# A change to a kernel

A Trainium2 kernel in Tile for eight cores. Each change is traced through the code before it is run; then its result is given, and at the end why.

## The inputs

From the reference program:

~~~python
D_MODEL = 1024
BATCH = 1
SEQ = 256
DEPTH = 1
MIX_WIDTH = D_MODEL
HEAD_DIM = 64
ATTN_WIDTH = MIX_WIDTH // 2
N_ATTN_HEADS = ATTN_WIDTH // HEAD_DIM
CONV_WIDTH = MIX_WIDTH - ATTN_WIDTH
CONV_GROUPS = 8
CONV_KERNEL = 31
MOBA_BLOCK = 256
MOBA_TOPK = 3
Q_CHUNK = 32
N_BUCKETS = 32
MAX_DISTANCE = 1024
FFN_HIDDEN = 2816
FFN_CONV = 3
EPS = 1e-6
NEG = -1e30
kernel_name = "hymba_moba_conformer_convffn_adaln"
_drawn_inputs = setup_float32
def setup_float32(seed: int = 0) -> dict:
    key = jax.random.key(0)
    ks = jax.random.split(key, 20)
    D, F = D_MODEL, FFN_HIDDEN
    n_in = 3 * ATTN_WIDTH + 2 * CONV_WIDTH
    nrm = jax.random.normal
    f32 = jnp.float32
    return {
        "x": nrm(ks[0], (BATCH, SEQ, D), f32),
        "c": nrm(ks[1], (BATCH, D), f32),
        "rel_bias": 0.5 * nrm(ks[2], (N_ATTN_HEADS, N_BUCKETS), f32),
        "ada_w": 0.5 * D ** -0.5 * nrm(ks[3], (DEPTH, D, 6 * D), f32),
        "ada_b": 0.02 * nrm(ks[4], (DEPTH, 6 * D), f32),
        "norm1_g": 1.0 + 0.05 * nrm(ks[5], (DEPTH, D), f32),
        "w_in": D ** -0.5 * nrm(ks[6], (DEPTH, D, n_in), f32),
        "q_norm_g": 1.0 + 0.05 * nrm(ks[7], (DEPTH, HEAD_DIM), f32),
        "k_norm_g": 1.0 + 0.05 * nrm(ks[8], (DEPTH, HEAD_DIM), f32),
        "conv_dw_w": CONV_KERNEL ** -0.5 * nrm(ks[9], (DEPTH, CONV_KERNEL, CONV_WIDTH), f32),
        "conv_dw_b": 0.02 * nrm(ks[10], (DEPTH, CONV_WIDTH), f32),
        "conv_norm_g": 1.0 + 0.05 * nrm(ks[11], (DEPTH, CONV_WIDTH), f32),
        "conv_norm_b": 0.02 * nrm(ks[12], (DEPTH, CONV_WIDTH), f32),
        "w_out": MIX_WIDTH ** -0.5 * nrm(ks[13], (DEPTH, MIX_WIDTH, D), f32),
        "norm2_g": 1.0 + 0.05 * nrm(ks[14], (DEPTH, D), f32),
        "w_up": D ** -0.5 * nrm(ks[15], (DEPTH, D, 2 * F), f32),
        "ffn_dw_w": FFN_CONV ** -0.5 * nrm(ks[16], (DEPTH, FFN_CONV, 2 * F), f32),
        "ffn_dw_b": 0.02 * nrm(ks[17], (DEPTH, 2 * F), f32),
        "w_down": F ** -0.5 * nrm(ks[18], (DEPTH, F, D), f32),
    }
def setup_float32(seed=0):
    import zlib
    import numpy as np
    out = dict(_drawn_inputs(seed))
    spreads = {}
    factors = {'rel_bias': 2.933,
     'ada_b': 2.775,
     'norm1_g': 6.585,
     'q_norm_g': 8.0,
     'k_norm_g': 8.0,
     'conv_dw_b': 8.0,
     'conv_norm_g': 7.189,
     'conv_norm_b': 29.733,
     'norm2_g': 3.757,
     'ffn_dw_b': 8.0}
    for name, (base, spread) in spreads.items():
        noise = np.random.default_rng([zlib.crc32(name.encode()), seed]).standard_normal(out[name].shape)
        drawn = base * np.exp(spread * noise) if base else spread * noise
        out[name] = __import__('jax').numpy.asarray(drawn.astype(out[name].dtype))
    for name, factor in factors.items():
        out[name] = (out[name] * factor).astype(out[name].dtype)
    return out
def setup_inputs():
    return {k: jnp.asarray(v).astype(jnp.bfloat16) for k, v in setup_float32(0).items()}
~~~

## The kernel

This version passes the check below.

~~~python
import numpy as np
import concourse.bass as bass
from concourse import mybir
AF = mybir.ActivationFunctionType
ALU = mybir.AluOpType
AX = mybir.AxisListType
BF = mybir.dt.bfloat16
FH = mybir.dt.float16
F32 = mybir.dt.float32
ALL8 = ("core_a", "core_b", "hbm")
BUCKET_STARTS = [0, 1, 2, 3, 4, 5, 6, 7, 8, 9, 10, 11, 12, 13, 14, 15, 16, 21, 27, 35, 46, 59, 77, 99, 128, 166, 216]
EPS = 1e-6
def input_shard_spec():
    return {
        "c": (None, ALL8),
        "rel_bias": (ALL8, None),
        "ada_w": (None, ALL8, None),
        "conv_dw_w": (None, None, ALL8),
        "conv_dw_b": (None, ALL8),
        "conv_norm_g": (None, ALL8),
        "conv_norm_b": (None, ALL8),
        "w_out": (None, None, ALL8),
        "w_down": (None, None, ALL8),
    }
def _onehot():
    import ml_dtypes
    oh = np.zeros((33, 384), np.float32)
    starts = np.array(BUCKET_STARTS)
    for j in range(384):
        d = j - 127
        oh[int(np.searchsorted(starts, d, side="right")) - 1 if d >= 0 else 32, j] = 1.0
    return oh.astype(ml_dtypes.bfloat16)
def _eye():
    import ml_dtypes
    return np.eye(128, dtype=np.float32).astype(ml_dtypes.bfloat16)
def kernel(tc, ins, outs):
    nc = tc.nc
    out = outs[0]
    V, S, G, T, SP = nc.vector, nc.scalar, nc.gpsimd, nc.tensor, nc.sync
    pid = SP.partition_id()
    oh_dram = nc.inline_tensor(_onehot(), name="t5_onehot")
    rank_dram = nc.inline_tensor(np.repeat(np.eye(8, dtype=np.float32)[:, None, :], 128, axis=1), name="rank_onehot")
    eye_dram = nc.inline_tensor(_eye(), name="eye128")
    ET = mybir.EngineType
    with tc.sbuf_pool(name="sb", bufs=1) as sb, tc.psum_pool(name="ps", bufs=1) as pp, tc.tile_pool(name="dr", bufs=1, space=bass.MemoryType.DRAM) as dr:
        with tc.manual_schedule(engines={ET.PE, ET.Activation, ET.DVE, ET.Pool, ET.SP}):
            body(tc, ins, out, V, S, G, T, SP, pid, sb, pp, dr, oh_dram, rank_dram, eye_dram)
def body(tc, ins, out, V, S, G, T, SP, pid, sb, pp, dr, oh_dram, rank_dram, eye_dram):
    def st(shape, dt, name):
        return sb.tile(shape, dt, name=name)
    def mm(name):
        return pp.tile([128, 512], F32, name=name, tag="mm", bufs=6)
    def sm(name):
        return pp.tile([128, 512], F32, name=name, tag="sm", bufs=2)
    def after(inst, *earlier):
        for e in earlier:
            tc.add_manual_dep(inst.ins, e.ins.name, mybir.DependencyInfo(mybir.DependencyClass.Sync, mybir.DependencyReason.DATA), reason="order")
        return inst
    c_t = st([128, 1], BF, "c_t")
    ada = st([128, 6144], BF, "ada")
    x_t = st([128, 2, 1024], BF, "x_t")
    eyeb = st([128, 128], BF, "eyeb")
    win = st([128, 8, 5, 64], BF, "win")
    stg1 = st([56, 128], BF, "stg1")
    stgA = st([16, 128], BF, "stgA")
    stgB = st([128, 128], BF, "stgB")
    stg3 = st([128, 736], BF, "stg3")
    oh = st([33, 384], BF, "oh")
    relc = st([33, 1], BF, "relc")
    rk = st([128, 8], F32, "rk")
    xo = st([128, 2, 128], BF, "xo")
    wout = st([128, 8, 128], BF, "wout")
    wupf = st([128, 5664], BF, "wup")
    wup = wupf[:, 0:5632].rearrange("p (k j n) -> p k j n", k=8, j=2)
    wdn = st([128, 3, 8, 128], BF, "wdn")
    m1s = st([128, 16], F32, "m1s")
    m1r = st([128, 8, 16], F32, "m1r")
    m2s = st([128, 32], F32, "m2s")
    m2r = st([128, 8, 32], F32, "m2r")
    ys = st([128, 256], BF, "ys")
    yr = st([128, 8, 256], BF, "yr")
    zs = st([128, 256], BF, "zs")
    zr = st([128, 8, 256], BF, "zr")
    qs = st([128, 2], F32, "qs")
    qr = st([128, 8, 2], F32, "qr")
    PT = ((0, 128), (128, 128))
    hr = [[st([128, (8, 8, 6)[i], 128], BF, f"hr{a}{i}") for i in range(3)] for a in range(2)]
    fs = [st([128, 128], BF, f"fs{a}") for a in range(2)]
    fr = [st([128, 8, 128], BF, f"fr{a}") for a in range(2)]
    onef = st([128, 384], FH, "onef")
    V.memset(onef[:], 1.0)
    V.memset(relc[32:33, :], -1e30)
    V.memset(stgA[0:1, 0:64], 0.0)
    V.memset(stgB[:], 0.0)
    V.memset(stg3[:], 0.0)
    SP.dma_start(out=ada[:, 0:1024], in_=ins["ada_w"][0, :, 0:1024])
    S.dma_start(out=c_t[:], in_=ins["c"][0].rearrange("(p o) -> p o", o=1))
    S.preload_act_table_set("natural_log_exp_and_others")
    SP.dma_start(out=ada[:, 1024:2048], in_=ins["ada_w"][0, :, 1024:2048])
    S.dma_start(out=x_t[:, 0, :], in_=ins["x"][0, 0:128, :])
    SP.dma_start(out=x_t[:, 1, :], in_=ins["x"][0, 128:256, :])
    wi = ins["w_in"][0].rearrange("(k p) (j n) -> p k j n", p=128, j=5)[:, :, :, bass.ds(pid * 64, 64)]
    S.dma_start(out=eyeb[:], in_=eye_dram[:])
    S.dma_start(out=stg1[0:48, :], in_=ins["ada_b"][0].rearrange("(r f) -> r f", f=128))
    SP.dma_start(out=win[:, :, 2, :], in_=wi[:, :, 1, :])
    SP.dma_start(out=stgB[5:13, :], in_=ins["norm2_g"][0].rearrange("(r f) -> r f", f=128))
    SP.dma_start(out=stgB[4:5, 64:128], in_=ins["conv_norm_b"][:])
    G.dma_start(out=stg1[48:56, :], in_=ins["norm1_g"][0].rearrange("(r f) -> r f", f=128))
    G.dma_start(out=oh[:], in_=oh_dram[:])
    G.dma_start(out=relc[0:32, :], in_=ins["rel_bias"][0].rearrange("(p o) -> p o", o=1))
    G.dma_start(out=stgA[0:1, 64:128], in_=ins["conv_dw_w"][0, 0:1, :])
    G.dma_start(out=stgA[1:16, :].rearrange("s (two c) -> s two c", two=2), in_=ins["conv_dw_w"][0, 1:31, :].rearrange("(s two) c -> s two c", two=2))
    fpar = st([128, 6, 4], F32, "fpar")
    mhalf = st([128, 2], F32, "mhalf")
    G.memset(fpar[:], 0.0)
    G.memset(mhalf[:], -0.5)
    o64 = st([128, 128], BF, "o64")
    csq = st([128, 256], BF, "csq")
    qk = st([128, 2, 256], FH, "qk")
    keK = st([128, 256], BF, "keK")
    keQ = st([128, 256], BF, "keQ")
    cvb = st([128, 1], FH, "cvb")
    v_t = st([128, 2, 128], BF, "v_t")
    yn = st([128, 2, 128], BF, "yn")
    cw = st([128, 16, 128], FH, "cw")
    bd = st([128, 128], BF, "bd")
    oneb = st([128, 128], BF, "oneb")
    ok1 = st([128, 1], BF, "ok1")
    epst = st([128, 1], F32, "epst")
    ainp = st([128, 288], FH, "ainp")
    V.memset(epst[:], EPS)
    V.memset(oneb[:], 1.0)
    V.memset(o64[:], 1.0 / 64)
    V.memset(csq[0:64, :], 0.0)
    V.memset(qk[64:128, :, :], 0.0)
    V.memset(cvb[0:64, :], 0.0)
    V.memset(v_t[:, :, 64:128], 1.0)
    V.memset(yn[:, :, 64:128], 0.0)
    V.memset(cw[:, :, 0:64], 0.0)
    V.memset(ok1[:], 1.0 / 1024)
    V.memset(keK[64:128, :], 0.0)
    V.memset(keQ[0:64, :], 0.0)
    V.memset(ainp[:, 0:32], 0.0)
    G.memset(wupf[:, 5632:5664], 0.0)
    V.memset(bd[:], 0.0)
    V.memset(bd[0:64, 0:64], 1.0 / 64)
    V.memset(bd[64:128, 64:128], 1.0 / 64)
    def warm(n, w=256, p=None):
        p = mm("warm") if p is None else p
        for _ in range(n):
            T.matmul(p[:, 0:w], lhsT=onef[:, 0:128], rhs=onef[:, 0:w], start=True, stop=True)
    with tc.collective(
        replica_groups=[list(range(8))],
        shared_outs=[m1r[:], m2r[:], yr[:], zr[:], qr[:], *[t[:] for h in hr for t in h], *[t[:] for t in fr]],
        sems=19,
    ) as cc:
        sems = cc.sems
        def send(dst, src, i):
            n = cc.remote_dma_broadcast_einops(dst, src, remote_sem=sems[i], repeat="R p f -> S p R f")
            cc.wait_inc(sems[i], n, acquire=[dst])
        ce = st([128, 1], F32, "ce")
        cs = st([128, 1], FH, "cs")
        S.activation(ce[:], c_t[:], AF.Exp, scale=-1.0)
        V.tensor_scalar(out=ce[:], in0=ce[:], scalar1=1.0, scalar2=None, op0=ALU.add)
        V.reciprocal(ce[:], ce[:])
        V.tensor_tensor(out=cs[:], in0=c_t[:], in1=ce[:], op=ALU.mult)
        warm(14)
        psm = sm("psm")
        for i in range(16):
            T.matmul(psm[:, i:i + 1], lhsT=ada[:, i * 128:(i + 1) * 128], rhs=cs[:], start=True, stop=True)
        warm(6)
        m1 = V.tensor_copy(m1s[:], psm[:, 0:16])
        send(m1r[:], m1s[:], 0)
        after(SP.dma_start(out=win[:, :, 3, :], in_=wi[:, :, 4, :]), m1)
        SP.dma_start(out=win[:, :, 0, :], in_=wi[:, :, 3, :])
        SP.dma_start(out=win[:, :, 1, :], in_=wi[:, :, 0, :])
        G.dma_start(out=stgB[0:1, 64:128], in_=ins["q_norm_g"][:])
        G.dma_start(out=stgB[1:2, 0:64], in_=ins["k_norm_g"][:])
        G.dma_start(out=stgB[2:3, 64:128], in_=ins["conv_dw_b"][:])
        G.dma_start(out=stgB[3:4, 64:128], in_=ins["conv_norm_g"][:])
        ps4 = sm("ps4")
        T.matmul(ps4[:, 0:384], lhsT=relc[:, 0:1].broadcast_to([33, 128]), rhs=oh[:], start=True, stop=True)
        par = st([128, 56], F32, "par")
        hpA = st([128, 16], BF, "hpA")
        cenf = st([128, 128], FH, "cenf")
        cen = cenf[:, 64:128]
        G.memset(cenf[:, 0:64], 0.0)
        ps1 = sm("ps1")
        T.matmul(ps1[:, 64:80], lhsT=stgA[:], rhs=eyeb[0:16, 0:16], start=True, stop=True)
        T.matmul(ps1[:, 0:56], lhsT=stg1[:], rhs=eyeb[0:56, 0:56], start=True, stop=True)
        warm(10)
        sq = st([128, 2, 512], BF, "sq")
        sv = st([128, 2, 512], BF, "sv")
        ss = st([128, 2, 2], F32, "ss")
        rx = st([128, 2], F32, "rx")
        dgx = st([128, 2, 128], FH, "dgx")
        for a in range(2):
            S.activation(sq[:, a, :], x_t[:, a, 0:512], AF.Square, accum_out=ss[:, 0, a:a + 1])
            V.scalar_tensor_tensor(out=sv[:, a, :], in0=x_t[:, a, 512:1024], scalar=1.0, in1=x_t[:, a, 512:1024], op0=ALU.mult, op1=ALU.mult, accum_out=ss[:, 1, a:a + 1])
        tb = st([128, 384], BF, "tb")
        S.activation(tb[:], ps4[:, 0:384], AF.Copy)
        tdr = dr.tile([128 * 384], BF, name="tdr")
        SP.dma_start(out=tdr[:].rearrange("(p f) -> p f", f=384), in_=tb[:])
        SP.dma_start(out=win[:, :, 4, :], in_=wi[:, :, 2, :])
        V.tensor_tensor(out=rx[:], in0=ss[:, 0, :], in1=ss[:, 1, :], op=ALU.add)
        V.tensor_copy(par[:], ps1[:, 0:56])
        S.activation(rx[:], rx[:], AF.Ln, scale=1.0 / 1024, bias=epst[:])
        S.activation(rx[:], rx[:], AF.Exp, scale=-0.5)
        mod = st([128, 48], F32, "mod")
        s1 = st([128, 8], F32, "s1")
        V.tensor_reduce(out=mod[:, 0:16], in_=m1r[:].rearrange("p r c -> p c r"), op=ALU.add, axis=AX.X)
        for h in range(2):
            V.tensor_scalar(out=cen[h * 64:(h + 1) * 64, :], in0=eyeb[h * 64:(h + 1) * 64, h * 64:(h + 1) * 64], scalar1=-1.0 / 64, scalar2=None, op0=ALU.add)
        V.tensor_tensor(out=mod[:, 0:16], in0=mod[:, 0:16], in1=par[:, 0:16], op=ALU.add)
        V.tensor_copy(hpA[:], ps1[:, 64:80])
        V.scalar_tensor_tensor(out=s1[:], in0=mod[:, 8:16], scalar=1.0, in1=par[:, 48:56], op0=ALU.add, op1=ALU.mult)
        for a in range(2):
            V.tensor_scalar(out=dgx[:, a, :], in0=eyeb[:], scalar1=rx[:, a:a + 1], scalar2=None, op0=ALU.mult)
        G.tensor_tensor(out=cw[:, :, 64:128], in0=cen.rearrange("p (o b) -> p o b", o=1).broadcast_to([128, 16, 64]), in1=hpA[:].rearrange("p (a o) -> p a o", o=1).broadcast_to([128, 16, 64]), op=ALU.mult)
        pst = [mm(f"pst{g}") for g in range(4)]
        KO = (2, 0, 3, 1, 6, 4, 7, 5)
        for k in (2, 3, 0, 1, 6, 7, 4, 5):
            for a in range(2):
                T.matmul(pst[k // 2][:, (k % 2) * 256 + a * 128:(k % 2) * 256 + (a + 1) * 128], lhsT=x_t[:, a, k * 128:(k + 1) * 128], rhs=dgx[:, a, :], start=True, stop=True)
        xn = st([128, 8, 256], FH, "xn")
        for k in KO:
            src = pst[k // 2][:, (k % 2) * 256:(k % 2 + 1) * 256]
            if k // 2 % 2 == 0:
                V.scalar_tensor_tensor(out=xn[:, k, :], in0=src, scalar=s1[:, k:k + 1], in1=mod[:, k:k + 1].broadcast_to([128, 256]), op0=ALU.mult, op1=ALU.add)
            else:
                S.activation(xn[:, k, :], src, AF.Identity, scale=s1[:, k:k + 1], bias=mod[:, k:k + 1])
        SP.dma_start(out=ada[:, 2048:4096], in_=ins["ada_w"][0, :, 2048:4096])
        wo = ins["w_out"][0]
        SP.dma_start(out=stg3[0:3, 0:704].rearrange("k (j n) -> k j n", j=2), in_=ins["ffn_dw_w"][0].rearrange("k (j n) -> k j n", j=2)[:, :, bass.ds(pid * 352, 352)])
        SP.dma_start(out=stg3[3:4, 0:704].rearrange("k (j n) -> k j n", j=2), in_=ins["ffn_dw_b"][:].rearrange("k (j n) -> k j n", j=2)[:, :, bass.ds(pid * 352, 352)])
        biasT = st([128, 256], BF, "biasT")
        SP.dma_start(out=biasT[:], in_=tdr[127:127 + 128 * 383].rearrange("(p f) -> p f", f=383)[:, 0:256])
        SP.dma_start(out=wout[0:64, :, :].rearrange("p q n -> p (q n)"), in_=wo[0:512, :].rearrange("(p q) n -> p (q n)", q=8))
        SP.dma_start(out=ada[:, 4096:6144], in_=ins["ada_w"][0, :, 4096:6144])
        SP.dma_start(out=wout[64:128, :, :].rearrange("p q n -> p (q n)"), in_=wo[512:1024, :].rearrange("(p q) n -> p (q n)", q=8))
        SP.dma_start(out=rk[:], in_=rank_dram[bass.ds(pid, 1), :, :].rearrange("o p f -> p (o f)"))
        SP.dma_start(out=xo[:], in_=ins["x"][0].rearrange("(a p) d -> p a d", p=128)[:, :, bass.ds(pid * 128, 128)])
        wu = ins["w_up"][0].rearrange("(k p) (j n) -> p k j n", p=128, j=2)[:, :, :, bass.ds(pid * 352, 352)]
        SP.dma_start(out=wup[:, :, 1, :], in_=wu[:, :, 1, :])
        SP.dma_start(out=wup[:, 0:3, 0, :], in_=wu[:, 0:3, 0, :])
        psK, psQ = mm("psK"), mm("psQ")
        def proj(ps, lo, ks):
            for k in ks:
                T.matmul(ps[:, 0:256], lhsT=win[:, k, lo:lo + 2, :].rearrange("p a b -> p (a b)"), rhs=xn[:, k, :], start=(k == KO[0]), stop=(k == KO[7]))
        rke = st([128, 256], F32, "rke")
        e1 = st([64, 256], F32, "e1")
        H0, H1 = slice(0, 128), slice(128, 256)
        psS, psT = mm("psS"), mm("psT")
        psC = [mm("psC0"), mm("psC1")]
        hpB = st([128, 13], F32, "hpB")
        ps2 = sm("ps2")
        pm = sm("pm")
        gq = st([128, 1], F32, "gq")
        cbb = st([128, 1], F32, "cbb")
        MI = (128, 128, 96)
        for k in range(0, 8, 2):
            proj(psK, 2, KO[k:k + 2])
            if k < 6:
                proj(psQ, 0, KO[k // 2:k // 2 + 1])
        T.matmul(ps2[:, 0:13], lhsT=stgB[:], rhs=eyeb[:, 0:13], start=True, stop=True)
        V.tensor_copy(hpB[:], ps2[:, 0:13])
        V.tensor_scalar(out=gq[64:128, :], in0=hpB[64:128, 0:1], scalar1=0.125, scalar2=None, op0=ALU.mult)
        V.tensor_copy(cvb[64:128, :], hpB[64:128, 2:3])
        S.activation(keK[0:64, :], psK[0:64, 0:256], AF.Square)
        S.activation(e1[:], psK[64:128, 0:256], AF.Exp, scale=-1.0)
        for h in (H0, H1):
            V.tensor_scalar(out=e1[:, h], in0=e1[:, h], scalar1=1e30, scalar2=1.0, op0=ALU.min, op1=ALU.add)
        proj(psQ, 0, KO[3:])
        T.matmul(pm[:, 0:256], lhsT=bd[:], rhs=keK[:], start=True, stop=True)
        S.activation(keQ[64:128, :], psQ[64:128, 0:256], AF.Square)
        V.reciprocal(e1[:, H0], e1[:, H0])
        for a in range(2):
            for k in range(8):
                T.matmul(psC[1][:, 128 + a * 64:128 + (a + 1) * 64], lhsT=xn[:, k, a * 128:(a + 1) * 128], rhs=win[:, k, 4, :], start=(k == 0), stop=(k == 7))
        T.matmul(psC[0][:, 256:512], lhsT=bd[:], rhs=keQ[:], start=True, stop=True)
        for j in range(2):
            for i in range(3):
                T.matmul(ps2[:, 64 + (j * 3 + i) * 4:64 + (j * 3 + i + 1) * 4], lhsT=stg3[:, j * 352 + i * 128:j * 352 + (i + 1) * 128], rhs=eyeb[:, 0:4], start=True, stop=True)
        def mod2(js):
            for i in js:
                T.matmul(ps2[:, 32 + i:33 + i], lhsT=ada[:, 2048 + i * 128:2048 + (i + 1) * 128], rhs=cs[:], start=True, stop=True)
        mod2(range(16))
        S.activation(rke[0:64, :], pm[0:64, 0:256], AF.Ln, bias=epst[0:64, :])
        S.activation(rke[64:128, :], psC[0][64:128, 256:512], AF.Ln, bias=epst[64:128, :])
        S.activation(rke[0:64, :], rke[0:64, :], AF.Exp, scale=-0.5)
        S.activation(rke[64:128, :], rke[64:128, :], AF.Exp, scale=-0.5)
        S.activation(e1[:, H1], e1[:, H1], AF.Ln)
        S.activation(e1[:, H1], e1[:, H1], AF.Exp, scale=-1.0)
        S.activation(v_t[:, :, 0:64], psC[1][:, 128:256].rearrange("p (a b) -> p a b", a=2), AF.Copy)
        def gated(t):
            V.tensor_tensor(out=ainp[64:128, 30 + t:158 + t], in0=psQ[0:64, t:t + 128], in1=e1[:, t:t + 128], op=ALU.mult)
            V.tensor_tensor(out=ainp[0:64, 31 + t:159 + t], in0=psQ[0:64, t:t + 128], in1=e1[:, t:t + 128], op=ALU.mult)
        gated(0)
        T.matmul(psS[:, 0:128], lhsT=biasT[:, 0:128], rhs=eyeb[:], start=True, stop=False)
        T.matmul(psS[:, 128:256], lhsT=biasT[:, 128:256], rhs=eyeb[:], start=False, stop=False)
        T.matmul(psS[:, 256:384], lhsT=biasT[:, 0:128], rhs=eyeb[:], start=False, stop=False)
        T.matmul(psT[:, 0:256], lhsT=eyeb[:], rhs=biasT[:, 0:256], start=True, stop=False)
        T.matmul(psT[:, 256:384], lhsT=eyeb[:], rhs=biasT[:, 0:128], start=False, stop=False)
        V.scalar_tensor_tensor(out=qk[0:64, 0, :], in0=psK[0:64, 0:256], scalar=hpB[0:64, 1:2], in1=rke[0:64, :], op0=ALU.mult, op1=ALU.mult)
        V.scalar_tensor_tensor(out=qk[0:64, 1, :], in0=psQ[64:128, 0:256], scalar=gq[64:128, :], in1=rke[64:128, :], op0=ALU.mult, op1=ALU.mult)
        gated(128)
        def conv(h, js):
            for j in js:
                T.matmul(psC[h][:, 0:128], lhsT=cw[:, j, :], rhs=ainp[:, 2 * j + h * 128:2 * j + h * 128 + 128], start=(j == 0), stop=(j == 15))
        conv(0, range(8))
        T.matmul(ps2[:, 16:17], lhsT=cenf[:], rhs=cvb[:], start=True, stop=True)
        V.tensor_copy(cbb[64:128, :], ps2[64:128, 16:17])
        conv(0, range(8, 14))
        T.matmul(psS[:, 0:128], lhsT=qk[:, 1, 0:128], rhs=qk[:, 0, 0:128], start=False, stop=False)
        T.matmul(psS[:, 128:384], lhsT=qk[:, 1, 128:256], rhs=qk[:, 0, :], start=False, stop=True)
        T.matmul(psT[:, 0:256], lhsT=qk[:, 0, 0:128], rhs=qk[:, 1, :], start=False, stop=False)
        T.matmul(psT[:, 256:384], lhsT=qk[:, 0, 128:256], rhs=qk[:, 1, 128:256], start=False, stop=False)
        conv(0, range(14, 16))
        conv(1, range(8))
        mod2(range(16, 32))
        nm = st([128, 2], F32, "nm")
        dn = st([128, 2, 128], BF, "dn")
        crs = st([128, 128], F32, "crs")
        cz = st([128, 256], F32, "cz")
        zc = st([128, 128], F32, "zc")
        pv = sm("pv")
        pT = st([128, 384], BF, "pT")
        rv = st([128, 1], F32, "rv")
        rvh = st([128, 1], FH, "rvh")
        V.tensor_reduce(out=nm[:, 0:1], in_=psS[:, 0:128], op=ALU.max, axis=AX.X, negate=True)
        S.activation(dn[:, 0, :], eyeb[:], AF.Copy, scale=nm[:, 0:1])
        V.tensor_reduce(out=nm[:, 1:2], in_=psS[:, 128:384], op=ALU.max, axis=AX.X, negate=True)
        V.tensor_scalar(out=dn[:, 1, :], in0=eyeb[:], scalar1=nm[:, 1:2], scalar2=None, op0=ALU.mult)
        S.activation(csq[64:128, H0], psC[0][64:128, 0:128], AF.Square, bias=cbb[64:128, :])
        T.matmul(psT[:, 0:256], lhsT=oneb[:], rhs=dn[:].rearrange("p a b -> p (a b)"), start=False, stop=False)
        T.matmul(psT[:, 256:384], lhsT=oneb[:], rhs=dn[:, 1, :], start=False, stop=True)
        T.matmul(pv[:, H0], lhsT=o64[:], rhs=csq[:, H0], start=True, stop=True)
        conv(1, range(8, 16))
        pte = S.activation(pT[:], psT[:, 0:384], AF.Exp)
        S.activation(crs[64:128, :], pv[64:128, H0], AF.Ln, bias=epst[64:128, :])
        S.activation(crs[64:128, :], crs[64:128, :], AF.Exp, scale=-0.5)
        S.preload_act_table_set("silu_and_others")
        m2c = V.tensor_copy(m2s[:], ps2[:, 32:64])
        send(m2r[:], m2s[:], 3)
        after(SP.dma_start(out=wup[:, 3:6, 0, :], in_=wu[:, 3:6, 0, :]), m2c)
        after(SP.dma_start(out=wup[:, 6:8, 0, :], in_=wu[:, 6:8, 0, :]), pte)
        for i in range(3):
            V.tensor_copy(fpar[0:MI[i], i:6:3, :], ps2[0:MI[i], 64:88].rearrange("p (j c) -> p j c", c=4)[:, i:6:3, :])
        fdg = st([128, 6, 3, 128], BF, "fdg")
        def mkfdg(j):
            G.tensor_tensor(out=fdg[:, j, :, :], in0=eyeb[:].rearrange("p (o b) -> p o b", o=1).broadcast_to([128, 3, 128]), in1=fpar[:, j, 0:3].rearrange("p (a o) -> p a o", o=1).broadcast_to([128, 3, 128]), op=ALU.mult)
        mkfdg(4)
        mkfdg(5)
        V.tensor_scalar(out=zc[64:128, :], in0=psC[1][64:128, 0:128], scalar1=cbb[64:128, :], scalar2=None, op0=ALU.add)
        psY, psL = mm("psY"), mm("psL")
        T.matmul(psY[:, 0:65], lhsT=pT[:, 0:128], rhs=v_t[:, 0, 0:65], start=True, stop=True)
        T.matmul(psY[:, 65:130], lhsT=pT[:, 128:256], rhs=v_t[:, 0, 0:65], start=True, stop=False)
        T.matmul(psY[:, 65:130], lhsT=pT[:, 256:384], rhs=v_t[:, 1, 0:65], start=False, stop=True)
        rl = st([128, 2], F32, "rl")
        V.reciprocal(rl[:], psY[:, 0:130].rearrange("p (a c) -> p a c", a=2)[:, :, 64])
        V.tensor_tensor(out=csq[64:128, H1], in0=zc[64:128, :], in1=zc[64:128, :], op=ALU.mult)
        T.matmul(pv[:, 256:257], lhsT=csq[:, H1], rhs=o64[:, 0:1], start=True, stop=True)
        V.tensor_tensor(out=yn[:, :, 0:64], in0=psY[:, 0:130].rearrange("p (a c) -> p a c", a=2)[:, :, 0:64], in1=rl[:].rearrange("p (a o) -> p a o", o=1).broadcast_to([128, 2, 64]), op=ALU.mult)
        msh = st([128, 8], F32, "msh")
        sh2 = st([128, 8], FH, "sh2")
        V.tensor_reduce(out=msh[:], in_=m2r[:, :, 8:16].rearrange("p r c -> p c r"), op=ALU.add, axis=AX.X)
        V.tensor_scalar(out=rv[:], in0=pv[:, 256:257], scalar1=EPS, scalar2=None, op0=ALU.add)
        G.tensor_tensor(out=rvh[:], in0=rv[:], in1=mhalf[:, 0:1], op=ALU.pow)
        V.scalar_tensor_tensor(out=cz[64:128, H0], in0=psC[0][64:128, 0:128], scalar=cbb[64:128, :], in1=crs[64:128, :], op0=ALU.add, op1=ALU.mult)
        V.tensor_tensor(out=sh2[:], in0=msh[:], in1=par[:, 24:32], op=ALU.add)
        psx = mm("psx")
        for a in range(2):
            T.matmul(psx[:, a * 128:(a + 1) * 128], lhsT=xo[:, a, :], rhs=eyeb[:], start=True, stop=True)
        for a in range(2):
            T.matmul(psL[:, a * 128:(a + 1) * 128], lhsT=yn[:, a, :], rhs=eyeb[:], start=True, stop=True)
        psB = sm("psB")
        nB = st([128, 6], F32, "nB")
        V.memset(nB[:], 0.0)
        def shift(j, ks=range(8)):
            for k in ks:
                for i in (range(3) if k < 7 else (2, 1, 0)):
                    m = MI[i]
                    T.matmul(psB[0:m, j * 3 + i:j * 3 + i + 1], lhsT=wup[:, k, j, i * 128:i * 128 + m], rhs=sh2[:, k:k + 1], start=(k == 0 and i == 0), stop=(k == 7 and i == 0))
        warm(3)
        shift(1, range(3))
        T.matmul(pv[:, 384:512], lhsT=rvh[:, 0:1].broadcast_to([128, 128]), rhs=eyeb[:], start=True, stop=True)
        shift(1, range(3, 8))
        shift(0, range(2))
        def ysend(half, lo, n, i):
            rows = slice(half * 64, half * 64 + 64)
            k = cc.remote_dma_broadcast_einops(yr[rows, :, lo:lo + n], ys[rows, lo:lo + n], remote_sem=sems[i], repeat="R (p q) f -> S (R p) q f", sizes={"q": 8})
            cc.wait_inc(sems[i], k, acquire=[yr[rows, :, lo:lo + n]])
        V.tensor_copy(ys[0:64, :], psL[0:64, 0:256])
        ysend(0, 0, 96, 1)
        S.activation(ys[64:128, 0:96], cz[64:128, 0:96], AF.Silu, scale=hpB[64:128, 3:4], bias=hpB[64:128, 4:5])
        ysend(1, 0, 96, 2)
        ysend(0, 96, 160, 18)
        V.tensor_reduce(out=mod[:, 16:48], in_=m2r[:].rearrange("p r c -> p c r"), op=ALU.add, axis=AX.X)
        V.tensor_tensor(out=cz[64:128, H1], in0=pv[64:128, 384:512], in1=zc[64:128, :], op=ALU.mult)
        S.activation(ys[64:128, 96:256], cz[64:128, 96:256], AF.Silu, scale=hpB[64:128, 3:4], bias=hpB[64:128, 4:5])
        ysend(1, 96, 160, 14)
        mkfdg(3)
        xoT = st([128, 256], F32, "xoT")
        S.activation(xoT[:], psx[:, 0:256], AF.Copy)
        V.tensor_tensor(out=mod[:, 16:48], in0=mod[:, 16:48], in1=par[:, 16:48], op=ALU.add)
        V.scalar_tensor_tensor(out=mod[:, 32:40], in0=mod[:, 32:40], scalar=1.0, in1=hpB[:, 5:13], op0=ALU.add, op1=ALU.mult)
        gsel = st([128, 4, 8], F32, "gsel")
        gown = st([128, 4], F32, "gown")
        gs = st([128, 1], F32, "gs")
        V.tensor_tensor(out=gsel[:], in0=mod[:, 16:48].rearrange("p (a b) -> p a b", a=4), in1=rk[:].rearrange("p (o b) -> p o b", o=1).broadcast_to([128, 4, 8]), op=ALU.mult)
        V.tensor_reduce(out=gown[:], in_=gsel[:], op=ALU.add, axis=AX.X)
        V.tensor_tensor(out=gs[:], in0=gown[:, 0:1], in1=gown[:, 2:3], op=ALU.mult)
        xs = st([128, 256], F32, "xs")
        S.activation(xs[:], psx[:, 0:256], AF.Copy, scale=gown[:, 2:3])
        dg2 = st([128, 128], FH, "dg2")
        V.tensor_scalar(out=dg2[:], in0=eyeb[:], scalar1=gown[:, 3:4], scalar2=None, op0=ALU.mult)
        g2r = st([128, 128], F32, "g2r")
        x2T = st([128, 2, 128], FH, "x2T")
        warm(3)
        OC = ((0, 64), (64, 32), (96, 96), (192, 64))
        psO = [None] * 4
        x2f = st([128, 256], F32, "x2f")
        for c, (lo, n) in enumerate(OC):
            psO[c] = mm(f"psO{c}")
            for r in range(8):
                T.matmul(psO[c][:, 0:n], lhsT=wout[:, r, :], rhs=yr[:, r, lo:lo + n], start=(r == 0), stop=(r == 7))
            if c == 1:
                pg = mm("pg")
                T.matmul(pg[:, 0:128], lhsT=onef[:, 0:128], rhs=dg2[:], start=True, stop=True)
                shift(0, range(2, 6))
        def zstep(c, lo, n):
            o = lo - OC[c][0]
            V.scalar_tensor_tensor(out=zs[:, lo:lo + n], in0=psO[c][:, o:o + n], scalar=gs[:], in1=xs[:, lo:lo + n], op0=ALU.mult, op1=ALU.add)
        def xstep(c):
            lo, n = OC[c]
            V.scalar_tensor_tensor(out=x2f[:, lo:lo + n], in0=psO[c][:, 0:n], scalar=gown[:, 0:1], in1=xoT[:, lo:lo + n], op0=ALU.mult, op1=ALU.add)
        def zsend(lo, n, i):
            send(zr[:, :, lo:lo + n], zs[:, lo:lo + n], i)
        zstep(0, 0, 64)
        zsend(0, 64, 4)
        mkfdg(2)
        zstep(1, 64, 32)
        for c in range(4):
            xstep(c)
        zstep(2, 96, 32)
        zsend(64, 64, 10)
        zstep(2, 128, 64)
        zstep(3, 192, 64)
        S.activation(g2r[:], pg[:, 0:128], AF.Copy)
        x2h = st([128, 256], FH, "x2h")
        sq2 = st([128, 256], BF, "sq2")
        for lo, n in ((0, 192), (192, 64)):
            S.activation(sq2[:, lo:lo + n], x2f[:, lo:lo + n], AF.Square)
        shift(0, range(6, 8))
        warm(1, 128)
        rbc = st([128, 256], F32, "rbc")
        hid = [[st([128, PT[a][1]], BF, f"hid{a}{i}") for i in range(3)] for a in range(2)]
        sg = [[st([128, PT[a][1]], BF, f"sg{a}{i}") for i in range(3)] for a in range(2)]
        psU, pd = {}, {}
        G3, U3 = [(1, i) for i in range(3)], [(0, i) for i in range(3)]
        order = [U3[0], G3[0], U3[1], G3[1], U3[2], G3[2]]
        ut = [[st([128, PT[a][1]], F32, f"ut{a}{i}") for i in range(6)] for a in range(2)]
        uw = [[st([128, 2, PT[a][1]], F32, f"uw{a}{i}") for i in range(6)] for a in range(2)]
        def pu(a, j, i):
            if (a, i) not in psU:
                psU[a, i] = mm(f"pu{a}{i}")
            return psU[a, i][:, j * 128:(j + 1) * 128]
        def up(a, j, i, lo=None, n=None, ks=range(8)):
            if lo is None:
                lo, n = (PT[a], (64, 64))[a == 0]
            o = lo - PT[a][0]
            p = pu(a, j, i)
            for k in ks:
                w0 = k * 704 + j * 352 + i * 128
                T.matmul(p[:, o:o + n], lhsT=wupf[:, w0:w0 + 128], rhs=zr[:, k, lo:lo + n], start=(k == 0), stop=(k == 7))
        def scale2(a, i):
            m = MI[i]
            lo, n = PT[a]
            V.tensor_tensor(out=hb[0:m, i:6:3, 2 + lo:2 + lo + n], in0=psU[a, i][0:m, 0:256].rearrange("p (j n) -> p j n", j=2), in1=rbc[0:m, lo:lo + n].rearrange("p (o n) -> p o n", o=1).broadcast_to([m, 2, n]), op=ALU.mult)
        def scale(a, j, i):
            m, jj = MI[i], j * 3 + i
            lo, n = PT[a]
            V.tensor_tensor(out=hb[0:m, jj, 2 + lo:2 + lo + n], in0=pu(a, j, i)[0:m, 0:n], in1=rbc[0:m, lo:lo + n], op=ALU.mult)
        pcs = {}
        def conv(a, j, i):
            m, jj = MI[i], j * 3 + i
            lo, n = PT[a]
            pc = pcs[a, j, i] = (mm, sm)[j](f"pc{a}{jj}")
            for k in range(3):
                T.matmul(pc[:, 0:n], lhsT=fdg[0:m, jj, k, :], rhs=hb[0:m, jj, k + lo:k + lo + n], start=(k == 0), stop=(k == 2))
        def silu(a, i):
            m, jj = MI[i], 3 + i
            src = pcs[a, 1, i][0:m, 0:PT[a][1]] if (a, 1, i) in pcs else ut[a][jj][0:m, :]
            S.activation(sg[a][i][0:m, :], src, AF.Silu, bias=bp[0:m, jj:jj + 1])
        def fuse(a, i):
            m = MI[i]
            V.scalar_tensor_tensor(out=hid[a][i][0:m, :], in0=pcs[a, 0, i][0:m, 0:PT[a][1]], scalar=bp[0:m, i:i + 1], in1=sg[a][i][0:m, :], op0=ALU.add, op1=ALU.mult)
        def tap(a, i, k):
            m = MI[i % 3]
            lo, n = PT[a]
            dst = ut[a][i][0:m, :] if k == 2 else uw[a][i][0:m, k, :]
            S.activation(dst, hb[0:m, i, k + lo:k + lo + n], AF.Identity, scale=fpar[0:m, i, k:k + 1], **({"bias": bp[0:m, i:i + 1]} if k == 2 and i < 3 else {}))
        def stt(a, i, k):
            m = MI[i % 3]
            lo, n = PT[a]
            t = ut[a][i][0:m, :]
            V.scalar_tensor_tensor(out=t, in0=hb[0:m, i, k + lo:k + lo + n], scalar=fpar[0:m, i, k:k + 1], in1=t, op0=ALU.mult, op1=ALU.add)
        def ptap(a, i, k):
            m = MI[i % 3]
            lo, n = PT[a]
            G.tensor_scalar(out=uw[a][i][0:m, k, :], in0=hb[0:m, i, k + lo:k + lo + n], scalar1=fpar[0:m, i, k:k + 1], scalar2=None, op0=ALU.mult)
        def tadd(a, i, k):
            m = MI[i % 3]
            V.tensor_tensor(out=ut[a][i][0:m, :], in0=ut[a][i][0:m, :], in1=uw[a][i][0:m, k, :], op=ALU.add)
        def tsum(a, i, k):
            m = MI[i % 3]
            G.tensor_tensor(out=ut[a][i][0:m, :], in0=ut[a][i][0:m, :], in1=uw[a][i][0:m, k, :], op=ALU.add)
        def gate(a, i):
            m = MI[i]
            V.tensor_tensor(out=hid[a][i][0:m, :], in0=ut[a][i][0:m, :], in1=sg[a][i][0:m, :], op=ALU.mult)
        def ship(a, i):
            s = (6, 7, 8, 9, 11, 12)[a * 3 + i]
            n = cc.remote_dma_broadcast_einops(hr[a][i][:], hid[a][i][0:MI[i], :], remote_sem=sems[s], repeat="R (p q) f -> S (R p) q f", sizes={"p": 16})
            cc.wait_inc(sems[s], n, acquire=[hr[a][i][:]])
        dn_seen = [0, 0]
        def down(a, i, lo=0, hi=8):
            rs = range(lo, min(hi, (8, 8, 6)[i]))
            parts = ((0, 128),) if a == 0 else ((0, 64), (64, 64))
            for c, n in parts:
                if (a, c) not in pd:
                    pd[a, c] = mm(f"pd{a}{c}")
                for x, r in enumerate(rs):
                    T.matmul(pd[a, c][:, 0:n], lhsT=hr[a][i][:, r, :], rhs=wdn[:, i, r, c:c + n], start=(dn_seen[a] + x == 0), stop=(dn_seen[a] + x == 21))
            dn_seen[a] += len(rs)
        for j, i in order[:2]:
            up(0, j, i, 0, 64)
        psr = sm("psr")
        for a in range(2):
            T.matmul(psr[:, a:a + 1], lhsT=sq2[:, a * 128:(a + 1) * 128], rhs=ok1[:], start=True, stop=True)
        for j, i in order[2:]:
            up(0, j, i, 0, 64)
        qsl = V.tensor_scalar(out=qs[:], in0=psr[:, 0:2], scalar1=EPS / 8, scalar2=None, op0=ALU.add)
        send(qr[:], qs[:], 5)
        zsend(128, 128, 13)
        V.tensor_copy(x2h[:], x2f[:])
        for i in range(3):
            q = (8, 8, 6)[i]
            ld = SP.dma_start(out=wdn[:, i, 0:q, :].rearrange("p q n -> p (q n)"), in_=ins["w_down"][0].rearrange("(r h) n -> r h n", h=352)[:, i * 128:i * 128 + q * 16, :].rearrange("r (p q) n -> r p (q n)", q=q))
            if i == 0:
                after(ld, qsl)
        for i in range(3):
            V.tensor_scalar(out=nB[0:MI[i], i:6:3], in0=psB[0:MI[i], i:6:3], scalar1=-1.0, scalar2=None, op0=ALU.mult)
        hb = st([128, 6, 258], BF, "hb")
        for h in range(2):
            V.tensor_copy(hb[:, :, h], nB[:])
        wsum = st([128, 6], F32, "wsum")
        bp = st([128, 6], F32, "bp")
        V.tensor_reduce(out=wsum[:], in_=fpar[:, :, 0:3], op=ALU.add, axis=AX.X)
        V.tensor_tensor(out=bp[:], in0=wsum[:], in1=nB[:], op=ALU.mult)
        r2 = st([128, 2], F32, "r2")
        r2r = V.tensor_reduce(out=r2[:], in_=qr[:].rearrange("p r c -> p c r"), op=ALU.add, axis=AX.X)
        V.tensor_tensor(out=bp[:], in0=fpar[:, :, 3], in1=bp[:], op=ALU.subtract)
        r2h = st([128, 2], FH, "r2h")
        for a in range(2):
            G.tensor_tensor(out=r2h[:, a:a + 1], in0=r2[:, a:a + 1], in1=mhalf[:, a:a + 1], op=ALU.pow)
        for j, i in order[2:4] + order[:2]:
            up(0, j, i, 64, 64)
        pq = [sm("pq0"), sm("pq1")]
        def bcast(a):
            T.matmul(pq[a][:, 0:128], lhsT=r2h[:, a:a + 1].broadcast_to([128, 128]), rhs=eyeb[:], start=True, stop=True)
            S.activation(rbc[:, a * 128:(a + 1) * 128], pq[a][:, 0:128], AF.Copy)
        def resid():
            px = sm("px")
            for a in range(2):
                T.matmul(px[:, a * 128:(a + 1) * 128], lhsT=x2h[:, a * 128:(a + 1) * 128], rhs=eyeb[:], start=True, stop=True)
            S.activation(x2T[:], px[:, 0:256].rearrange("p (a b) -> p a b", a=2), AF.Copy)
        bcast(0)
        plan = (
            (up, 1, 1, 1), (scale2, 0, 1), (bcast, 1), (scale2, 0, 0), (up, 1, 0, 1), (tap, 0, 1, 2),
            (tap, 0, 0, 2), (ptap, 0, 0, 1), (scale2, 1, 1), (stt, 0, 1, 1), (ptap, 0, 0, 0), (tap, 1, 1, 2),
            (up, 0, 0, 2), (up, 0, 1, 2), (conv, 0, 1, 1), (conv, 1, 1, 1), (up, 1, 0, 0), (tsum, 0, 0, 1),
            (scale2, 0, 2), (stt, 0, 1, 0), (silu, 0, 1), (stt, 1, 1, 1), (up, 1, 1, 0), (gate, 0, 1),
            (conv, 0, 1, 0), (up, 1, 0, 2), (stt, 1, 1, 0), (silu, 1, 1), (conv, 0, 1, 2), (ship, 0, 1),
            (tsum, 0, 0, 0), (scale, 1, 0, 0), (tap, 0, 2, 1), (gate, 1, 1), (up, 1, 1, 2), (tap, 0, 2, 2),
            (scale, 1, 1, 0), (tsum, 0, 2, 1), (silu, 0, 0), (conv, 1, 1, 0), (gate, 0, 0), (tap, 1, 0, 2),
            (down, 0, 1, 0, 4), (ship, 1, 1), (silu, 0, 2), (stt, 0, 2, 0), (stt, 1, 0, 1), (gate, 0, 2),
            (scale2, 1, 2), (stt, 1, 0, 0), (silu, 1, 0), (down, 0, 1, 4, 8), (conv, 1, 1, 2), (ship, 0, 0),
            (silu, 1, 2), (resid,), (conv, 1, 0, 2), (ship, 0, 2), (down, 1, 1, 4, 8), (gate, 1, 0),
            (fuse, 1, 2), (down, 0, 0, 4, 8), (down, 0, 0, 0, 4), (down, 0, 2, 3, 6), (ship, 1, 0), (ship, 1, 2),
            (down, 0, 2, 0, 3), (down, 1, 1, 0, 4), (down, 1, 0, 0, 4), (down, 1, 0, 4, 8), (down, 1, 2, 0, 8),
        )
        for f, *args in plan:
            f(*args)
        fm = [st([128, 128], FH, f"fm{a}") for a in range(2)]
        def fmul(a, c, n):
            V.tensor_tensor(out=fm[a][:, c:c + n], in0=pd[a, c][:, 0:n], in1=g2r[:, c:c + n], op=ALU.mult)
        def fadd(a, c, n, i):
            r = V.tensor_tensor(out=fs[a][:, c:c + n], in0=fm[a][:, c:c + n], in1=x2T[:, a, c:c + n], op=ALU.add)
            send(fr[a][:, :, c:c + n], fs[a][:, c:c + n], i)
            return r
        fmul(0, 0, 128)
        fadd(0, 0, 128, 15)
        fmul(1, 0, 64)
        fadd(1, 0, 64, 16)
        fmul(1, 64, 64)
        last = fadd(1, 64, 64, 17)
        for a in range(2):
            after(SP.dma_start(out=out[0, a * 128:(a + 1) * 128, :], in_=fr[a][:].rearrange("p r f -> p (r f)")), last)
~~~

## The check

Each version is built for the chip and then run in the instruction-level simulator with its race detector on. The run must end, and the outputs must be finite and agree with the reference within bounds. A version can fail by a data race, a semaphore race, a deadlock, NaN or inf, wrong values, a read of memory that it has not written, or a refusal by the build. The simulator fills memory that was never written with NaN and refuses most reads of bytes that still belong to an earlier tile. Tile gives a tile its slot at its first write; tiles of one tag take their slots in the order in which the code first writes them, while other ready work may be reordered; a deadlock over slots is found when the kernel is built.

## Change 1, to the kernel above

~~~diff
--- before.py
+++ after.py
@@ -320,13 +320,12 @@
         mod2(range(16, 32))
         nm = st([128, 2], F32, "nm")
         dn = st([128, 2, 128], BF, "dn")
-        crs = st([128, 128], F32, "crs")
         cz = st([128, 256], F32, "cz")
-        zc = st([128, 128], F32, "zc")
+        zc = st([128, 256], F32, "zc")
         pv = sm("pv")
         pT = st([128, 384], BF, "pT")
-        rv = st([128, 1], F32, "rv")
-        rvh = st([128, 1], FH, "rvh")
+        rv = st([128, 2], F32, "rv")
+        rvh = st([128, 2], FH, "rvh")
         V.tensor_reduce(out=nm[:, 0:1], in_=psS[:, 0:128], op=ALU.max, axis=AX.X, negate=True)
         S.activation(dn[:, 0, :], eyeb[:], AF.Copy, scale=nm[:, 0:1])
         V.tensor_reduce(out=nm[:, 1:2], in_=psS[:, 128:384], op=ALU.max, axis=AX.X, negate=True)
@@ -334,45 +333,46 @@
         S.activation(csq[64:128, H0], psC[0][64:128, 0:128], AF.Square, bias=cbb[64:128, :])
         T.matmul(psT[:, 0:256], lhsT=oneb[:], rhs=dn[:].rearrange("p a b -> p (a b)"), start=False, stop=False)
         T.matmul(psT[:, 256:384], lhsT=oneb[:], rhs=dn[:, 1, :], start=False, stop=True)
-        T.matmul(pv[:, H0], lhsT=o64[:], rhs=csq[:, H0], start=True, stop=True)
+        T.matmul(pv[:, 0:1], lhsT=csq[:, H0], rhs=o64[:, 0:1], start=True, stop=True)
         conv(1, range(8, 16))
         pte = S.activation(pT[:], psT[:, 0:384], AF.Exp)
-        S.activation(crs[64:128, :], pv[64:128, H0], AF.Ln, bias=epst[64:128, :])
-        S.activation(crs[64:128, :], crs[64:128, :], AF.Exp, scale=-0.5)
         S.preload_act_table_set("silu_and_others")
+        V.tensor_scalar(out=zc[64:128, H0], in0=psC[0][64:128, 0:128], scalar1=cbb[64:128, :], scalar2=None, op0=ALU.add)
         m2c = V.tensor_copy(m2s[:], ps2[:, 32:64])
         send(m2r[:], m2s[:], 3)
         after(SP.dma_start(out=wup[:, 3:6, 0, :], in_=wu[:, 3:6, 0, :]), m2c)
         after(SP.dma_start(out=wup[:, 6:8, 0, :], in_=wu[:, 6:8, 0, :]), pte)
+        def rvar(h, col):
+            V.tensor_scalar(out=rv[:, h:h + 1], in0=pv[:, col:col + 1], scalar1=EPS, scalar2=None, op0=ALU.add)
+            G.tensor_tensor(out=rvh[:, h:h + 1], in0=rv[:, h:h + 1], in1=mhalf[:, 0:1], op=ALU.pow)
+        def rmul(h):
+            T.matmul(pv[:, 128 + h * 128:256 + h * 128], lhsT=rvh[:, h:h + 1].broadcast_to([128, 128]), rhs=eyeb[:], start=True, stop=True)
+        rvar(0, 0)
         for i in range(3):
             V.tensor_copy(fpar[0:MI[i], i:6:3, :], ps2[0:MI[i], 64:88].rearrange("p (j c) -> p j c", c=4)[:, i:6:3, :])
         fdg = st([128, 6, 3, 128], BF, "fdg")
         def mkfdg(j):
             G.tensor_tensor(out=fdg[:, j, :, :], in0=eyeb[:].rearrange("p (o b) -> p o b", o=1).broadcast_to([128, 3, 128]), in1=fpar[:, j, 0:3].rearrange("p (a o) -> p a o", o=1).broadcast_to([128, 3, 128]), op=ALU.mult)
-        mkfdg(4)
-        mkfdg(5)
-        V.tensor_scalar(out=zc[64:128, :], in0=psC[1][64:128, 0:128], scalar1=cbb[64:128, :], scalar2=None, op0=ALU.add)
+        V.tensor_scalar(out=zc[64:128, H1], in0=psC[1][64:128, 0:128], scalar1=cbb[64:128, :], scalar2=None, op0=ALU.add)
         psY, psL = mm("psY"), mm("psL")
         T.matmul(psY[:, 0:65], lhsT=pT[:, 0:128], rhs=v_t[:, 0, 0:65], start=True, stop=True)
         T.matmul(psY[:, 65:130], lhsT=pT[:, 128:256], rhs=v_t[:, 0, 0:65], start=True, stop=False)
         T.matmul(psY[:, 65:130], lhsT=pT[:, 256:384], rhs=v_t[:, 1, 0:65], start=False, stop=True)
+        rmul(0)
         rl = st([128, 2], F32, "rl")
         V.reciprocal(rl[:], psY[:, 0:130].rearrange("p (a c) -> p a c", a=2)[:, :, 64])
-        V.tensor_tensor(out=csq[64:128, H1], in0=zc[64:128, :], in1=zc[64:128, :], op=ALU.mult)
-        T.matmul(pv[:, 256:257], lhsT=csq[:, H1], rhs=o64[:, 0:1], start=True, stop=True)
+        G.tensor_tensor(out=csq[64:128, H1], in0=zc[64:128, H1], in1=zc[64:128, H1], op=ALU.mult)
         V.tensor_tensor(out=yn[:, :, 0:64], in0=psY[:, 0:130].rearrange("p (a c) -> p a c", a=2)[:, :, 0:64], in1=rl[:].rearrange("p (a o) -> p a o", o=1).broadcast_to([128, 2, 64]), op=ALU.mult)
+        V.tensor_tensor(out=cz[64:128, H0], in0=pv[64:128, 128:256], in1=zc[64:128, H0], op=ALU.mult)
         msh = st([128, 8], F32, "msh")
         sh2 = st([128, 8], FH, "sh2")
-        V.tensor_reduce(out=msh[:], in_=m2r[:, :, 8:16].rearrange("p r c -> p c r"), op=ALU.add, axis=AX.X)
-        V.tensor_scalar(out=rv[:], in0=pv[:, 256:257], scalar1=EPS, scalar2=None, op0=ALU.add)
-        G.tensor_tensor(out=rvh[:], in0=rv[:], in1=mhalf[:, 0:1], op=ALU.pow)
-        V.scalar_tensor_tensor(out=cz[64:128, H0], in0=psC[0][64:128, 0:128], scalar=cbb[64:128, :], in1=crs[64:128, :], op0=ALU.add, op1=ALU.mult)
-        V.tensor_tensor(out=sh2[:], in0=msh[:], in1=par[:, 24:32], op=ALU.add)
         psx = mm("psx")
         for a in range(2):
             T.matmul(psx[:, a * 128:(a + 1) * 128], lhsT=xo[:, a, :], rhs=eyeb[:], start=True, stop=True)
         for a in range(2):
             T.matmul(psL[:, a * 128:(a + 1) * 128], lhsT=yn[:, a, :], rhs=eyeb[:], start=True, stop=True)
+        T.matmul(pv[:, 1:2], lhsT=csq[:, H1], rhs=o64[:, 0:1], start=True, stop=True)
+        rvar(1, 1)
         psB = sm("psB")
         nB = st([128, 6], F32, "nB")
         V.memset(nB[:], 0.0)
@@ -382,27 +382,27 @@
                     m = MI[i]
                     T.matmul(psB[0:m, j * 3 + i:j * 3 + i + 1], lhsT=wup[:, k, j, i * 128:i * 128 + m], rhs=sh2[:, k:k + 1], start=(k == 0 and i == 0), stop=(k == 7 and i == 0))
         warm(3)
-        shift(1, range(3))
-        T.matmul(pv[:, 384:512], lhsT=rvh[:, 0:1].broadcast_to([128, 128]), rhs=eyeb[:], start=True, stop=True)
-        shift(1, range(3, 8))
-        shift(0, range(2))
+        rmul(1)
+        shift(1, range(6))
         def ysend(half, lo, n, i):
             rows = slice(half * 64, half * 64 + 64)
             k = cc.remote_dma_broadcast_einops(yr[rows, :, lo:lo + n], ys[rows, lo:lo + n], remote_sem=sems[i], repeat="R (p q) f -> S (R p) q f", sizes={"q": 8})
             cc.wait_inc(sems[i], k, acquire=[yr[rows, :, lo:lo + n]])
+        silu0 = S.activation(ys[64:128, 0:96], cz[64:128, 0:96], AF.Silu, scale=hpB[64:128, 3:4], bias=hpB[64:128, 4:5])
+        ysend(1, 0, 96, 2)
         V.tensor_copy(ys[0:64, :], psL[0:64, 0:256])
         ysend(0, 0, 96, 1)
-        S.activation(ys[64:128, 0:96], cz[64:128, 0:96], AF.Silu, scale=hpB[64:128, 3:4], bias=hpB[64:128, 4:5])
-        ysend(1, 0, 96, 2)
         ysend(0, 96, 160, 18)
+        V.tensor_reduce(out=msh[:], in_=m2r[:, :, 8:16].rearrange("p r c -> p c r"), op=ALU.add, axis=AX.X)
         V.tensor_reduce(out=mod[:, 16:48], in_=m2r[:].rearrange("p r c -> p c r"), op=ALU.add, axis=AX.X)
-        V.tensor_tensor(out=cz[64:128, H1], in0=pv[64:128, 384:512], in1=zc[64:128, :], op=ALU.mult)
+        V.tensor_tensor(out=sh2[:], in0=msh[:], in1=par[:, 24:32], op=ALU.add)
+        V.tensor_tensor(out=mod[:, 16:48], in0=mod[:, 16:48], in1=par[:, 16:48], op=ALU.add)
+        V.tensor_tensor(out=cz[64:128, H1], in0=pv[64:128, 256:384], in1=zc[64:128, H1], op=ALU.mult)
         S.activation(ys[64:128, 96:256], cz[64:128, 96:256], AF.Silu, scale=hpB[64:128, 3:4], bias=hpB[64:128, 4:5])
         ysend(1, 96, 160, 14)
-        mkfdg(3)
+        mkfdg(4)
         xoT = st([128, 256], F32, "xoT")
         S.activation(xoT[:], psx[:, 0:256], AF.Copy)
-        V.tensor_tensor(out=mod[:, 16:48], in0=mod[:, 16:48], in1=par[:, 16:48], op=ALU.add)
         V.scalar_tensor_tensor(out=mod[:, 32:40], in0=mod[:, 32:40], scalar=1.0, in1=hpB[:, 5:13], op0=ALU.add, op1=ALU.mult)
         gsel = st([128, 4, 8], F32, "gsel")
         gown = st([128, 4], F32, "gown")
@@ -411,12 +411,12 @@
         V.tensor_reduce(out=gown[:], in_=gsel[:], op=ALU.add, axis=AX.X)
         V.tensor_tensor(out=gs[:], in0=gown[:, 0:1], in1=gown[:, 2:3], op=ALU.mult)
         xs = st([128, 256], F32, "xs")
-        S.activation(xs[:], psx[:, 0:256], AF.Copy, scale=gown[:, 2:3])
+        for lo, n in ((0, 96), (96, 160)):
+            S.activation(xs[:, lo:lo + n], psx[:, lo:lo + n], AF.Copy, scale=gown[:, 2:3])
         dg2 = st([128, 128], FH, "dg2")
         V.tensor_scalar(out=dg2[:], in0=eyeb[:], scalar1=gown[:, 3:4], scalar2=None, op0=ALU.mult)
         g2r = st([128, 128], F32, "g2r")
         x2T = st([128, 2, 128], FH, "x2T")
-        warm(3)
         OC = ((0, 64), (64, 32), (96, 96), (192, 64))
         psO = [None] * 4
         x2f = st([128, 256], F32, "x2f")
@@ -427,7 +427,8 @@
             if c == 1:
                 pg = mm("pg")
                 T.matmul(pg[:, 0:128], lhsT=onef[:, 0:128], rhs=dg2[:], start=True, stop=True)
-                shift(0, range(2, 6))
+                shift(1, range(6, 8))
+                shift(0, range(3))
         def zstep(c, lo, n):
             o = lo - OC[c][0]
             V.scalar_tensor_tensor(out=zs[:, lo:lo + n], in0=psO[c][:, o:o + n], scalar=gs[:], in1=xs[:, lo:lo + n], op0=ALU.mult, op1=ALU.add)
@@ -438,7 +439,7 @@
             send(zr[:, :, lo:lo + n], zs[:, lo:lo + n], i)
         zstep(0, 0, 64)
         zsend(0, 64, 4)
-        mkfdg(2)
+        mkfdg(5)
         zstep(1, 64, 32)
         for c in range(4):
             xstep(c)
@@ -451,8 +452,7 @@
         sq2 = st([128, 256], BF, "sq2")
         for lo, n in ((0, 192), (192, 64)):
             S.activation(sq2[:, lo:lo + n], x2f[:, lo:lo + n], AF.Square)
-        shift(0, range(6, 8))
-        warm(1, 128)
+        shift(0, range(3, 8))
         rbc = st([128, 256], F32, "rbc")
         hid = [[st([128, PT[a][1]], BF, f"hid{a}{i}") for i in range(3)] for a in range(2)]
         sg = [[st([128, PT[a][1]], BF, f"sg{a}{i}") for i in range(3)] for a in range(2)]
@@ -542,6 +542,8 @@
         qsl = V.tensor_scalar(out=qs[:], in0=psr[:, 0:2], scalar1=EPS / 8, scalar2=None, op0=ALU.add)
         send(qr[:], qs[:], 5)
         zsend(128, 128, 13)
+        mkfdg(3)
+        mkfdg(2)
         V.tensor_copy(x2h[:], x2f[:])
         for i in range(3):
             q = (8, 8, 6)[i]
~~~

### Trace

1. Hunks in diff order.
- Declarations: `crs` goes; `zc` becomes [128, 256] F32, `rv` [128, 2] F32, `rvh` [128, 2] FH.
- Half-0 variance: `pv[:, 0:1]` from `csq[:, H0]` replaces the [128, 128] product. The Ln/Exp pair goes. `zc[64:128, H0]` is added, with helpers `rvar` and `rmul` and the call `rvar(0, 0)`. `mkfdg(4)` and `mkfdg(5)` leave this place.
- `zc` H1 takes columns 128:256; `rmul(0)` fills `pv[:, 128:256]`; the `csq` H1 square moves to GpSimd; `cz` H0 is now a product of `pv` and `zc`. The writes of `msh` and `sh2` leave this place. `pv[:, 1:2]` and `rvar(1, 1)` come after the `psL` matmuls.
- After `warm(3)`: `rmul(1)` and `shift(1, range(6))`.
- Sends: `ysend(1, 0, 96, 2)` goes first. The `msh`, `mod`, `sh2` and `cz` H1 writes come after `ysend(0, 96, 160, 18)`. `mkfdg(3)` becomes `mkfdg(4)`.
- `xs` is split 96 + 160; a `warm(3)` goes; at `c == 1` stand `shift(1, range(6, 8))` and `shift(0, range(3))`.
- `mkfdg(5)` replaces `mkfdg(2)`; `shift(0, range(3, 8))` replaces `shift(0, range(6, 8))` and a `warm`; `mkfdg(3)` and `mkfdg(2)` follow `zsend(128, 128, 13)`.

2. Half-0 variance. Does `pv[:, 0:1]` hold the variance per position? `lhsT=csq[:, H0]` has 128 position columns and K = 128 channels, so output partition n gets the sum over channels of `csq[p, n]` / 64. Rows 0:64 of `csq` were zeroed by `V.memset(csq[0:64, :], 0.0)`. `rvar` adds EPS and raises to `mhalf[:, 0:1]` = -0.5, on [128, 1]. The largest result is 1e-6 to the -0.5, which is 1000 and fits fp16. `rmul(0)` contracts the broadcast column with `eyeb`: out[m, n] = rvh[n]. The product with `zc` H0 has the same meaning as the old `crs` form.

3. Operands of the new instructions. `V.tensor_tensor(out=cz[64:128, H0], in0=pv[64:128, 128:256], in1=zc[64:128, H0]...)` has one PSUM input, within the one-PSUM-input limit that the Trainium skill's page on PSUM gives VectorE. The GpSimd square reads `zc` and writes `csq`, both SBUF, so the rule that GpSimd cannot touch PSUM is kept; `rvar`'s pow reads `rv` and `mhalf`, also SBUF.

4. `pv` bank sharing. Columns 0, 1, 128:256 and 256:384 lie in one 2 KiB bank. Each matmul there is `start=True, stop=True`, so clearing bits harms no open group. Could PE write `pv[:, 1:2]` while VectorE reads columns 128:256? The `cz` H0 read is written earlier in the code on the same tile, and Tile serializes two engines on one bank within a tensor.

5. `psB` accumulation. Does `shift(0, ...)` with its `start` at k = 0, i = 0 clear the bits of an unfinished `j = 1` group? The order is `shift(1, range(6))`, then `shift(1, range(6, 8))`, then `shift(0, range(3))`, then k = 3..7. The `j = 1` columns are finished, at k = 7, before the second clear. The accumulation order holds.

6. The operand of those matmuls. `shift` issues at once `T.matmul(psB[0:m, ...], lhsT=wup[:, k, j, ...], rhs=sh2[:, k:k + 1], ...)`. Who writes `sh2` before the first call? In the old code the line `V.tensor_tensor(out=sh2[:], in0=msh[:], in1=par[:, 24:32], op=ALU.add)` stood before `psx = mm("psx")`, ahead of every `shift`. The diff removes it there. The remaining order is: `sh2 = st([128, 8], FH, "sh2")`; `psx` and `psL` matmuls; `rvar(1, 1)`; `V.memset(nB[:], 0.0)`; `def shift`; `warm(3)`; `rmul(1)`; `shift(1, range(6))`. Only after `ysend(0, 96, 160, 18)` come the `msh` reduce and the `sh2` add.

7. Can anything else fill `sh2` in time? The name has one writer in the printed code, and no memset. `sh2` has its own name, so no earlier tile carries its bytes under that name. Could Tile hold the matmul until the later add? Dependencies are taken from the access history as instructions are traced: the read is traced first with no writer before it, so no read-after-write edge exists. The later add becomes a write after a read and must follow the matmul. The body is under `manual_schedule` for PE and DVE, which gives no ground for the PE queue to move `shift` behind the add.

8. First trips by hand. For k = 0 and i = 0, 1, 2, PE reads `wup[:, 0, 1, ...]` and `sh2[:, 0:1]`, all 128 partitions, none written. The same holds to k = 5, so 18 matmuls of the `j = 1` shift read the unwritten tile. Trips k = 6, 7 at `c == 1` and all of `shift(0, ...)` read it after the add. The tile also has no slot yet, since a slot comes with the first write, and that write is still ahead in the code. Were NaN taken as data, columns 3 to 5 of `psB` would carry it into `nB`, `hb` and `bp`.

9. Remaining places. `fdg` planes used by the plan's convs are 2, 3, 4 and 5; all four are made before the plan runs. `cz[64:128, 0:96]` is written before the Silu that `silu0` names. The `xs` halves cover 0:256. Semaphores 1 and 2 swap position only, with distinct rows. For tag `sm`, `psB` needs `ps2` gone, and its last read, the `fpar` copies, is earlier in the code; `psr` needs `pv` gone, and `cz` H1 is earlier. For `mm`, the removed `warm` tiles only ease slots.

10. Weighing. The arithmetic of the new variance path, the bank order and the slots hold. One fault is certain on every schedule: `shift(1, range(6))` reads `sh2` before its only writer. It is met as a read of never-written memory, either when the tile without a slot is read at build or when the simulator checks the bytes; NaN in `psB` would be only its consequence. The forecast is a failed check by an unwritten read.

Verdict before the run: it reads memory that it has not written, or goes out of bounds (chance of passing: 3 in 100).

### Result

The version read memory that it had not written, or went out of bounds.

~~~text
concourse.bass_interp.WorkerFailure: Worker process crashed during simulation: 1 (exit code 1), 2 (exit code 1), 3 (exit code 1), 4 (exit code 1), 5 (exit code 1), 6 (exit code 1), 7 (exit code 1), 8 (exit code 1)
Worker 1 raised RuntimeError: Attempt to read data for sbuf tensor sh2_541 (id: 89) accessed memory that's uninitialized
(The other workers' errors are in this exception's `raised`, and on stderr.)
~~~

## Trying a fix

Steps 6 to 8 found this fault. The message's uninitialized `sh2_541` is the tile `sh2`, read by the 18 matmuls of `shift(1, range(6))`. Moving that call behind the `sh2` add supplies the missing order without altering either the PE queue's or VectorE's own order.

~~~diff
--- before.py
+++ after.py
@@ -384,5 +384,4 @@
         warm(3)
         rmul(1)
-        shift(1, range(6))
         def ysend(half, lo, n, i):
             rows = slice(half * 64, half * 64 + 64)
@@ -397,4 +396,5 @@
         V.tensor_reduce(out=mod[:, 16:48], in_=m2r[:].rearrange("p r c -> p c r"), op=ALU.add, axis=AX.X)
         V.tensor_tensor(out=sh2[:], in0=msh[:], in1=par[:, 24:32], op=ALU.add)
+        shift(1, range(6))
         V.tensor_tensor(out=mod[:, 16:48], in0=mod[:, 16:48], in1=par[:, 16:48], op=ALU.add)
         V.tensor_tensor(out=cz[64:128, H1], in0=pv[64:128, 256:384], in1=zc[64:128, H1], op=ALU.mult)
~~~

Every `shift` now follows the `sh2` add, so each read has a traced writer. No PE instruction lies between the old and new places, so `psB` keeps its turn in tag `sm` and its `k` order. The add needs `m2r`, whose send precedes it and needs no `shift`, so no cycle arises. What remains is a fault that the first stop hid, in the new `pv` path or the fp16 `rvh` for half 0; both look sound. Chance of passing: 90 in 100.

The patched version passed the check.

The pass confirms that the read before the write was the only fault the check met. The patch cures it: the six trips now depend on the `sh2` add, and no order beyond that data dependency is added. It gives up only the call's printed place ahead of the `ys` sends; the PE order is the same. No other place needs mending. The patched version was not run on a chip.

## Why change 1 failed

Tile derives a dependency from accesses already traced. A read with no earlier write gets no producer to wait for, and a later write can only be ordered after that read. In the passing kernel the add preceded `psx = mm("psx")`, ahead of every `shift`, so that dependency held the matmuls.

A chip would meet the fault too (not run): the PE would multiply whatever SBUF held, and `psB` columns 3 to 5 would carry it into `nB`, `hb` and `bp`.

The trace in hindsight. The forecast was right. Step 6 decided it, by asking who writes `sh2` before the first `shift`; step 7 ruled out a second writer and a reordering, and the count in step 8 holds: 6 trips of 3 matmuls are 18.

Step 10 left open whether the build or the simulator would object; the simulator did, so the build had let the read through. Step 7's remark that the PE queue is not reordered rests on `manual_schedule`; that `shift` cannot move behind the add follows already from the write after a read, by which the add must follow the matmul. The doubts closed in steps 2 to 5 and 9 are supported by the patched version passing with those lines unchanged, except that `shift(1, range(6))` stands later, still first among the `shift` calls.

To carry over. When a change moves the write of an operand later in a Tile kernel, find every read of that name, including reads inside helpers such as `shift`, and check that each read still stands after the write that it needs.
